# A change to a kernel

A Trainium2 kernel in Tile. Each change is traced through the code before it is run; then its result is given, and at the end why.

## The inputs

From the reference program:

~~~python
D_MODEL = 1024
BATCH = 1
SEQ = 128
DEPTH = 2
DEC_BATCH = 1
DEC_SEQ = 1024
PAST_LEN = 128
GRID_W = 64
HD = 64
SCALE = 1.0 / math.sqrt(HD)
BLK = 128
H_A = 8
KV_A = 2
G_A = H_A // KV_A
WINDOW = 128
D_A = H_A * HD
D_LRU = 512
LRU_BLOCKS = 8
LRU_BW = D_LRU // LRU_BLOCKS
CONV_W = 4
LRU_C = 8.0
H_C = 4
DV_C = 2 * HD
D_C = H_C * DV_C
N_BRANCH = 3
ROPE_BASE = 10000.0
ROPE_FREQS = HD // 4
EPS = 1e-6
SPLIT_SIZES = (D_A, KV_A * HD, KV_A * HD, D_A,
               D_LRU, D_LRU,
               H_C * 2 * HD, H_C * 2 * HD, D_C, D_C,
               N_BRANCH * D_MODEL)
IN_COLS = sum(SPLIT_SIZES)
kernel_name = "hybrid_dit_swa_rglru_diffattn_step"
~~~

The reference program's inputs, by name, type and shape:

~~~text
x_prompt: float32 [1, 128, 1024]
x_sample: float32 [1, 1024, 1024]
cache_a_k: float32 [1, 2, 128, 2, 64]
cache_a_v: float32 [1, 2, 128, 2, 64]
cache_c_k: float32 [1, 2, 128, 4, 2, 64]
cache_c_v: float32 [1, 2, 128, 4, 128]
state_lru: float32 [1, 2, 2, 512]
c: float32 [1, 1024]
c_ctx: float32 [1024]
norm_g: float32 [2, 1024]
mod_w: float32 [2, 1024, 3072]
mod_b: float32 [2, 3072]
w_in: float32 [2, 1024, 7424]
qn_a: float32 [2, 64]
kn_a: float32 [2, 64]
sink_a: float32 [2, 8]
conv_w: float32 [2, 4, 512]
conv_b: float32 [2, 512]
lru_wa: float32 [2, 2, 8, 64, 64]
lru_ba: float32 [2, 2, 512]
lru_wx: float32 [2, 2, 8, 64, 64]
lru_bx: float32 [2, 2, 512]
lru_lam: float32 [2, 2, 512]
qn_c: float32 [2, 64]
kn_c: float32 [2, 64]
lam_q1: float32 [2, 64]
lam_k1: float32 [2, 64]
lam_q2: float32 [2, 64]
lam_k2: float32 [2, 64]
subln_c: float32 [2, 128]
w_br_a: float32 [2, 512, 1024]
w_br_b: float32 [2, 512, 1024]
w_br_c: float32 [2, 512, 1024]
w_out: float32 [2, 1024, 1024]
~~~

## The kernel

This version passes the check below. Parts that the changes do not touch are left out, as marked.

~~~python
import math
from contextlib import ExitStack
import numpy as np
import concourse.bass as bass
import concourse.tile as tile
from concourse import mybir
from concourse._compat import with_exitstack
F32 = mybir.dt.float32
F32R = mybir.dt.float32r
I32 = mybir.dt.int32
AF = mybir.ActivationFunctionType
ALU = mybir.AluOpType
AX = mybir.AxisListType
DM = 1024
DEPTH = 2
NTOK = 1152
NT = 9
KT = 8
EPS = 1e-6
NEG = -1.0e30
HPO = 2000
TPO = 1500
MLAG = 1
LAG2 = (7, 8)
NLAG = 3
LRU0 = 4
NMOD = 8
MODW = (0, 2, 4, 6, 8)
WUK = 1
XPOS = 1
XT = 'EDT'
XT3 = 'ET'
BGQ = (2, 2, 2, 3, 2, 1)
BG0 = (6, 2, 2, 1, 1, 0)
BGA = (3, 2, 2, 2, 2, 2)
RINGS = {"S": 26, "P": 7, "T": 2, "Q": 2, "W": 7, "D": 3, "E": 2, "cx": 1, "tab": 1}
CQA, CKA, CVA, CGA, CXB, CGB, CQC, CKC, CVC, CGC, CMG = (
    0, 512, 640, 768, 1280, 1792, 2304, 2816, 3328, 3840, 4352)
R_NG, R_MB, R_CW, R_CB, R_BA, R_BX, R_LM, R_ST, R_SL = 0, 8, 32, 48, 52, 60, 68, 76, 84
@with_exitstack
def hybrid_dit_kernel(ctx, tc, I, O):
    nc = tc.nc
    PSUM = bass.MemoryType.PSUM
    big = ctx.enter_context(tc.tile_pool(name="big", bufs=1))
    psp = ctx.enter_context(tc.tile_pool(name="ps", bufs=1, space=PSUM))
    drp = ctx.enter_context(tc.tile_pool(name="dr", bufs=1, space=bass.MemoryType.DRAM))
    PSB = {"s": 4, "t": 3, "o": 1}
    def ps(tag, *shape):
        return psp.tile([128] + list(shape), F32, tag=tag, name="ps_" + tag, bufs=PSB[tag])
    def tl(tag, *shape, bufs=1):
        return big.tile([128] + list(shape), F32, tag=tag, name=tag, bufs=bufs)
    def al(tag, name, *shape):
        return big.tile([128] + list(shape), F32, tag=tag, name=name, bufs=RINGS[tag])
    def r(ap):
        return ap.bitcast(F32R)
    def bc(ap, axis, n):
        sl = [slice(None)] * axis + [None]
        ap = ap[tuple(sl)]
        shp = list(ap.shape)
        shp[axis] = n
        return ap.to_broadcast(shp)
    V, A, Pq, T = nc.vector, nc.scalar, nc.gpsimd, nc.tensor
    def dma(out, in_):
        nc.sync.dma_start(out=out, in_=in_)
    def acopy(out, in_, scale=1.0):
        A.activation(out=out, in_=in_, func=AF.Copy, scale=scale)
    def tt(e, out, a, b, op):
        e.tensor_tensor(out=out, in0=a, in1=b, op=op)
    def ts(e, out, a, s1, op0, s2=None, op1=None):
        if op1 is None:
            e.tensor_scalar(out=out, in0=a, scalar1=s1, scalar2=None, op0=op0)
        else:
            e.tensor_scalar(out=out, in0=a, scalar1=s1, scalar2=s2, op0=op0, op1=op1)
    def stt(out, a, s, b, op0, op1):
        V.scalar_tensor_tensor(out=out, in0=a, scalar=s, in1=b, op0=op0, op1=op1)
    ident = tl("ident", 128)
    one = tl("one", 1)
    xres = drp.tile([NT, 128, DM], F32, name="xres")
    osp = [drp.tile([4, 128, NTOK], F32, name=f"osp{b}") for b in range(3)]
    xsp, gsp = (drp.tile([4, 128, NTOK], F32, name=n) for n in ("xsp", "gsp"))
    ysp = drp.tile([8, 128, NTOK], F32, name="ysp")
    V.memset(one, 1.0)
    def rsqrt(x, n, scale, eps=None):
        o = tl("rsq", 4, 12, bufs=3)
        ms, y, h, t = (o[:, i, 0:n] for i in range(4))
        if eps is None:
            ts(V, ms, x, scale, ALU.mult, EPS, ALU.add)
        else:
            stt(ms, x, scale, eps, ALU.mult, ALU.add)
        ts(V, y.bitcast(I32), ms.bitcast(I32), 1, ALU.logical_shift_right)
        ts(V, y.bitcast(I32), y.bitcast(I32), -1.0, ALU.mult, float(0x5F3759DF), ALU.add)
        ts(V, h, ms, -0.5, ALU.mult)
        for _ in range(3):
            tt(V, t, y, y, ALU.mult)
            tt(V, t, t, h, ALU.mult)
            stt(y, t, 1.5, y, ALU.add, ALU.mult)
        return y
    def split(hi, lo, raw, eh="A", el="P"):
        if eh == "A":
            acopy(r(hi), raw)
        else:
            V.tensor_copy(r(hi), raw)
        tt(Pq if el == "P" else V, r(lo), raw, hi, ALU.subtract)
    def ws_load(wcols, kt):
        raw = al("W", "wsraw", kt, 128)
        wcols(raw)
        hi, lo = al("W", "wsh", kt, 128), al("W", "wsl", kt, 128)
        split(hi, lo, raw)
        return hi, lo
    def w_in_cols(l, c0):
        def f(lo):
            dma(lo, I["w_in"][l, :, c0:c0 + 128].rearrange("(k p) n -> p k n", p=128))
        return f
    def mm3(out, lh, ll, rh, rl, first, last):
        T.matmul(out=out, lhsT=r(lh), rhs=r(rh), start=first, stop=False)
        T.matmul(out=out, lhsT=r(lh), rhs=r(rl), start=False, stop=False)
        T.matmul(out=out, lhsT=r(ll), rhs=r(rh), start=False, stop=last)
    class Lay:
        pass
    def hchunk(L, c, k):
        return L.hh[k][:, 3 * c:3 * c + 3, :], L.hl[k][:, 3 * c:3 * c + 3, :]
    def ws_chunk(L, hi, lo, c):
        p = ps("s", 384)
        for k in range(KT):
            a, b = hchunk(L, c, k)
            mm3(p, hi[:, k, :], lo[:, k, :], a, b, k == 0, k == KT - 1)
        return p
    def ws_gemm(L, wcols, consume):
        hi, lo = ws_load(wcols, KT)
        for c in range(3):
            consume(c, ws_chunk(L, hi, lo, c))
    def layer_vectors(l):
        D = Ls[l].D = Lay()
        D.l = l
        rows = al("E", "rows", 128)
        V.memset(rows, 0.0)
        D.cols = tl("cols", 128, bufs=2)
        D.modt = tl("modt", 24, 2, bufs=2)
        D.gs = tl("gs", 2, 8, bufs=2)
        for n, (r0, ap) in enumerate((
                (R_NG, I["norm_g"][l].rearrange("(k n) -> k n", n=128)),
                (R_MB, I["mod_b"][l].rearrange("(k n) -> k n", n=128)),
                (R_CW, I["conv_w"][l].rearrange("j (k n) -> (j k) n", n=128)),
                (R_CB, I["conv_b"][l].rearrange("(k n) -> k n", n=128)),
                (R_BA, I["lru_ba"][l].rearrange("d (k n) -> (d k) n", n=128)),
                (R_BX, I["lru_bx"][l].rearrange("d (k n) -> (d k) n", n=128)),
                (R_LM, I["lru_lam"][l].rearrange("d (k n) -> (d k) n", n=128)),
                (R_ST, I["state_lru"][0, l].rearrange("d (k n) -> (d k) n", n=128)),
                (R_SL, I["subln_c"][l:l + 1, :]))):
            dma(rows[r0:r0 + ap.shape[0], :], ap)
            if n % 2:
                yield
        p = ps("t", 128)
        T.transpose(p, rows, ident)
        V.tensor_copy(D.cols, p)
        yield
    def layer_scalars(D):
        l, cols = D.l, D.cols
# ... lines 159 to 161 left out
        for i, nm in enumerate(("lam_q1", "lam_k1", "lam_q2", "lam_k2")):
            dma(lt[:, i, :], I[nm][l:l + 1, :].to_broadcast([128, 64]))
        lt2 = lt.rearrange("p (a b) d -> p a b d", a=2)
        pr = raw[:, 256:384].rearrange("p (i d) -> p i d", d=64)
# ... lines 166 to 170 left out
        ts(V, lamc[:, 3:4], lamc[:, 3:4], -lam_init, ALU.add)
        sink, sink8, sub1 = tl("sink", 8, bufs=2), tl("sink8", 8, bufs=2), tl("sub1", 1, bufs=2)
        hba, hbx, kcol, nkcol = (tl(n, 8, bufs=2) for n in ("hba", "hbx", "kcol", "nkcol"))
        D.sink, D.sink8, D.sub1, D.hba, D.hbx, D.kcol, D.nkcol = sink, sink8, sub1, hba, hbx, kcol, nkcol
        D.fin = tl("fin", 8)
        dma(sink, I["sink_a"][l:l + 1, :].to_broadcast([128, 8]))
        ts(V, sink8, sink, 8.0, ALU.mult)
        ts(V, sub1, cols[:, R_SL:R_SL + 1], 0.5 * (1.0 - lam_init), ALU.mult)
        ts(V, hba, cols[:, R_BA:R_BA + 8], 0.5, ALU.mult)
        ts(V, hbx, cols[:, R_BX:R_BX + 8], 0.5, ALU.mult)
# ... lines 181 to 189 left out
        NS = 9
# ... lines 191 to 200 left out
    def silu_c():
# ... lines 202 to 204 left out
        dma(rows[8:16, :], I["c_ctx"].rearrange("(k n) -> k n", n=128))
        p = ps("t", 128)
        T.transpose(p, rows, ident)
        cv, th, sc = tl("cv", 2, 8), tl("thc", 2, 8), tl("sc", 8, 2)
        V.tensor_copy(cv.rearrange("p s k -> p (s k)"), p[:, 0:16])
# ... lines 210 to 213 left out
    def mod_rows(D, b0, n):
        pr = ps("s", 128 * n)[0:2, :]
        for k0 in range(0, KT, 2):
            w = al("S", "modw", 2, 128 * n)
# ... lines 218 to 220 left out
            if k < KT - 1:
                yield
        row = al("D", "mrow", 128 * n)[0:2, :]
        acopy(row, pr)
        p = ps("t", n, 2)
        for b in range(n):
            T.transpose(p[:, b, :], row[:, 128 * b:128 * b + 128], ident[0:2, 0:2])
        for s in range(2):
            tt(V, D.modt[:, b0:b0 + n, s], p[:, :, s], D.cols[:, R_MB + b0:R_MB + b0 + n], ALU.add)
        yield
    def mod_gs(D, k0, k1):
        for s in range(2):
            stt(D.gs[:, s, k0:k1], D.modt[:, 8 + k0:8 + k1, s], 1.0, D.cols[:, R_NG + k0:R_NG + k1],
                ALU.add, ALU.mult)
    def alloc_h(L, old=()):
        hs = [t.rearrange("p (t n) -> p t n", n=128) for t in old]
        hs += [al("S", "h", 9, 128) for _ in range(2 * KT - len(hs))]
        L.hh, L.hl = hs[0::2], hs[1::2]
    def to_h(L, c, k, xn, tags):
        D = L.D
        p = ps(tags[k % len(tags)], 3, 128)
        for t in range(3):
            T.transpose(p[:, t, :], xn(t, k), ident)
        for (t0, t1, s) in (((0, 1, 1), (1, 3, 0)) if c == 0 else ((0, 3, 0),)):
            if k % 4 == 3:
# ... lines 246 to 251 left out
    def load_unit_consts(L):
        l = L.l
        tab = tl("tab", 20, 64)
        L.cos, L.sin, L.gain = tab[:, 0:8], tab[:, 8:16], tab[:, 16:20]
        dma(L.cos, I["ropecos"].rearrange("(i p) n -> p i n", p=128))
        dma(L.sin, I["ropesin"].rearrange("(i p) n -> p i n", p=128))
        for i, nm in enumerate(("qn_c", "kn_c", "qn_a", "kn_a")):
            dma(L.gain[:, i, :], I[nm][l:l + 1, :].to_broadcast([128, 64]))
    def load_wu(L, groups, early=False):
        src = I["w_in"][L.l].rearrange("(k p) n -> p k n", p=128)
        raws, w = [], []
        def conv(raw):
            m = raw.shape[1]
            hi, lo = al("W", "uwh", m, 384), al("W", "uwl", m, 384)
            split(hi, lo, raw, "A", "P")
            return [(hi[:, j, :], lo[:, j, :]) for j in range(m)]
        for k0 in (0, 3, 6):
            m = min(3, KT - k0)
            raw = al("W", "wuraw", m, 384)
            for g, c0 in enumerate(groups):
                dma(raw[:, :, 128 * g:128 * g + 128], src[:, k0:k0 + m, c0:c0 + 128])
            raws.append(raw)
            if not early:
                w += conv(raws.pop())
        for raw in raws:
            w += conv(raw)
        return w
    def tok_gemm(L, i, w):
        p = ps("s", 384)
        for k in range(KT):
            mm3(p, L.hh[k][:, i, :], L.hl[k][:, i, :], w[k][0], w[k][1], k == 0, k == KT - 1)
        return p
    def qk_rows(L, i0, pss, gains, dsts, eng=None):
        Pe = eng or Pq
        nt, nh = len(pss), 2 * len(gains)
        raw, tmp = al("D", "qkraw", nt, nh, 64), al("D", "qktmp", nt, nh, 64)
        rs = tl("qkss", 12, bufs=2)[:, 0:nt * nh]
        f2 = lambda ap: ap.rearrange("p t h d -> p (t h) d")
        for t in range(nt):
            acopy(raw[:, t, :, :], pss[t][:, 0:64 * nh].rearrange("p (h d) -> p h d", d=64))
        A.activation(out=tmp, in_=raw, func=AF.Square)
        V.tensor_reduce(out=rs, in_=f2(tmp), axis=AX.X, op=ALU.add)
        y = rsqrt(rs, nt * nh, 1.0 / 64)
        tt(V, f2(raw), f2(raw), bc(y, 2, 64), ALU.mult)
        g0 = 0
        while g0 < len(gains):
            g1 = g0
            while g1 < len(gains) and gains[g1] == gains[g0]:
                g1 += 1
            hs = slice(2 * g0, 2 * g1)
            g = L.gain[:, gains[g0], :][:, None, None, :].to_broadcast([128, nt, 2 * (g1 - g0), 64])
            tt(Pe, raw[:, :, hs, :], raw[:, :, hs, :], g, ALU.mult)
            g0 = g1
        t0 = 1 if i0 == 0 else 0
        n = nt - t0
        b0 = i0 + t0 - 1
        ra = raw.rearrange("p t h (a s f) -> p t h a s f", a=2, s=2)
        ta = tmp.rearrange("p t h (a s f) -> p t h a s f", a=2, s=2)
        sa = L.sin.rearrange("p i (a s f) -> p i a s f", a=2, s=2)
        for t in range(t0, nt):
            for s in range(2):
                sinb = sa[:, i0 + t - 1, None, :, s, :].to_broadcast([128, nh, 2, 16])
                tt(Pe, ta[:, t, :, :, s, :], ra[:, t, :, :, 1 - s, :], sinb, ALU.mult)
        cosb = L.cos[:, b0:b0 + n, None, :].to_broadcast([128, n, nh, 64])
        tt(Pe, raw[:, t0:nt, :, :], raw[:, t0:nt, :, :], cosb, ALU.mult)
        for g, dst in enumerate(dsts):
            hs = slice(2 * g, 2 * g + 2)
            if dst is None:
                dst = raw[:, :, hs, :]
            elif t0:
                Pe.tensor_copy(dst[:, 0, :, :], raw[:, 0, hs, :])
            tt(Pe, dst[:, t0:nt, :, :], raw[:, t0:nt, hs, :], tmp[:, t0:nt, hs, :], ALU.add)
        return raw
    def put_k(d0, d1, p):
        lo, up = slice(0, 64), slice(64, 128)
        acopy(r(d0[lo]), p[lo])
        acopy(r(d1[up]), p[up])
        tt(V, r(d0[up]), p[lo], d0[lo], ALU.subtract)
        tt(V, r(d1[lo]), p[up], d1[up], ALU.subtract)
    def q_conv(src, nb):
        e = al("E", "qdup", nb, 2, 64)
        V.tensor_copy(e[:, :, 0, :], src)
        acopy(e[:, :, 1, :], src)
        q = al("Q", "qhl", 2, nb, 128)
        p = ps("t", nb, 128)
        for b in range(nb):
            T.transpose(p[:, b, :], e[:, b, :, :].rearrange("p s d -> p (s d)"), ident)
        acopy(r(q[:, 0]), p)
        tt(V, r(q[:, 1]), p, q[:, 0], ALU.subtract)
        return q
    def gate_silu(L, c0, put):
        gate = al("S", "gate", NTOK)
        def f(c, p):
            t = al("D", "gt", 384)
            A.activation(out=t, in_=p, func=AF.Tanh, scale=0.5)
            stt(gate[:, c * 384:(c + 1) * 384], t, 1.0, p, ALU.add, ALU.mult)
        hi, lo = ws_load(w_in_cols(L.l, c0), KT)
        put(gate)
        for c in range(3):
            f(c, ws_chunk(L, hi, lo, c))
            yield
    class Unit:
        pass
    def c_groups(h):
        return [CQC + 128 * h, CKC + 128 * h, CVC + 128 * h]
    def qkv_gemm(L, u, w, gains, okey, oval, eng=None):
        u.q, u.kr, u.vr = al("S", "uq", 9, 2, 64), al("S", "ukr", 9, 2, 64), al("S", "uvr", 9, 128)
        for i0 in range(0, 9, 3):
            pss = []
            for t in range(3):
                p = tok_gemm(L, i0 + t, w)
                acopy(u.vr[:, i0 + t, :], p[:, 256:384])
                pss.append(p)
                if t < 2:
                    yield
            ii = slice(i0, i0 + 3)
            qk_rows(L, i0, pss, gains, [u.q[:, ii, :, :], u.kr[:, ii, :, :]], eng)
            if i0 == 0:
                dma(okey, u.kr[:, 0, :, :])
                dma(oval, u.vr[:, 0, :])
            yield
    def k_conv(u, cache, kdst):
        kc = al("E", "kc", 128)
        dma(kc, cache)
        kt = lambda i: u.kr[:, i, :, :].rearrange("p h d -> p (h d)")
        for c in range(3):
            p = ps("t", 3, 128)
            for t in range(3):
                b = 3 * c + t
                T.transpose(p[:, t, :], kt(b + 1) if b < 8 else kc, ident)
            for d0, d1, s, n in kdst(3 * c, 3):
                put_k(d0, d1, p[:, s:s + n, :])
        p = ps("t", 128)
        T.transpose(p, kt(0), ident)
        u.x = al("cx", "xkv", 4, 128)
        u.xk = [u.x[:, 0], u.x[:, 1]]
# ... lines 388 to 401 left out
    def c_kconv(L, u, h):
        u.k = [al("S", "ck", 9, 128) for _ in range(2)]
        k_conv(u, I["cache_c_k"][0, L.l, :, h, :, :].rearrange("t m d -> t (m d)"),
               lambda b0, n: [(u.k[0][:, b0:b0 + n, :], u.k[1][:, b0:b0 + n, :], 0, n)])
    def c_probs(L, u, i, q, t):
        sm = tl("csm", 16, bufs=3)
# ... lines 408 to 411 left out
        for mp in range(2):
            S = al("P", "P", 1152)
            Ss.append(S)
            qh, ql = r(q[:, 0, 2 * t + mp, :]), r(q[:, 1, 2 * t + mp, :])
            for c in range(3 if i else 1):
                n = 384 if i else 128
                kk = r(u.k[mp][:, 3 * c:3 * c + 3, :] if i else u.xk[mp])
                p = ps("s", n)
                T.matmul(out=p, lhsT=qh, rhs=kk, start=True, stop=False)
                T.matmul(out=p, lhsT=ql, rhs=kk, start=False, stop=True)
                V.tensor_scalar(out=S[:, n * c:n * c + n], in0=p, scalar1=1.0, scalar2=NEG,
                                op0=ALU.mult, op1=ALU.max, accum_out=mx[:, mp, c:c + 1])
# ... lines 424 to 430 left out
        for mp, acc in ((1, l1), (0, l0)):
            A.activation(out=Ss[mp][:, 0:n], in_=Ss[mp][:, 0:n], func=AF.Exp, scale=0.125,
                         bias=nm[:, mp:mp + 1], accum_out=acc)
        V.reciprocal(al_, l1)
        stt(al_, l0, L.D.lamc[:, 3:4], al_, ALU.mult, ALU.mult)
        stt(Ss[0][:, 0:n], Ss[1][:, 0:n], al_, Ss[0][:, 0:n], ALU.mult, ALU.add)
        return Ss[0]
    def c_pv(L, u, tiles, Ps):
        w = 128 * len(tiles)
        nb = 1 if tiles[0] == 0 else 9
        po = ps("o", w)
        for b0 in range(0, nb, 2):
            n = min(2, nb - b0)
            p = ps("t", n, w)
            for b in range(n):
                for j, Pm in enumerate(Ps):
                    T.transpose(p[:, b, j * 128:(j + 1) * 128], Pm[:, (b0 + b) * 128:(b0 + b + 1) * 128], ident)
            pt = al("T", "PT", 2, n, w)
            th, tlo = pt[:, 0], pt[:, 1]
            acopy(r(th), p)
            tt(V, r(tlo), p, th, ALU.subtract)
            for b in range(n):
                kb = b0 + b
                vh, vl = u.xv if nb == 1 else (u.v[0][:, kb, :], u.v[1][:, kb, :])
                mm3(po, vh, vl, th[:, b, :], tlo[:, b, :], kb == 0, kb == nb - 1)
        acopy(u.o[:, tiles[0] * 128:tiles[0] * 128 + w], po)
    def c_finish(L, u, h):
        sq = al("T", "sq", 1152)
        A.activation(out=sq, in_=u.o, func=AF.Square)
        p = ps("t", 9)
        for i in range(9):
            T.matmul(out=p[:, i:i + 1], lhsT=sq[:, i * 128:(i + 1) * 128], rhs=one, start=True, stop=True)
        e2 = tl("e2", 9)
        stt(e2, u.l0, EPS, u.l0, ALU.mult, ALU.mult)
        y = rsqrt(p, 9, 1.0 / 128, e2)
        for c in range(3):
            pb = ps("t", 3, 128)
            for t in range(3):
                i = 3 * c + t
                T.matmul(out=pb[:, t, :], lhsT=y[:, i:i + 1].to_broadcast([128, 128]), rhs=ident, start=True, stop=True)
            oc = u.o[:, c * 384:(c + 1) * 384].rearrange("p (t n) -> p t n", t=3)
            stt(oc, oc, L.D.sub1, pb, ALU.mult, ALU.mult)
            tt(Pq, u.o[:, c * 384:(c + 1) * 384], u.o[:, c * 384:(c + 1) * 384],
               u.gate[:, c * 384:(c + 1) * 384], ALU.mult)
        dma(osp[2][h], u.o)
    KROW = ((0, 1, 8, 2, 3, 8, 4, 5, 6), (5, 6, 7, 8))
    WIN = ((0, 0, 3, 2), (0, 0, 4, 0), (0, 1, 4, 0), (0, 3, 4, 0),
           (0, 4, 4, 0), (0, 5, 4, 4), (1, 0, 4, 5), (1, 1, 3, 0))
    def a_kconv(L):
        l, u = L.l, L.ua
        t1 = [al("S", "ak", 9, 128) for _ in range(2)]
        t2 = al("S", "ak2", 2, 4, 128)
        u.k = [(t1[kv], t2[:, kv]) for kv in range(2)]
        def kdst(b0, n):
            out = []
            for row in range(2):
                pos = 0
                while pos < len(KROW[row]):
                    b = KROW[row][pos]
                    if not b0 <= b < b0 + n:
                        pos += 1
                        continue
                    m = 1
                    while b + m < b0 + n and KROW[row][pos + m:pos + m + 1] == (b + m,):
                        m += 1
                    out.append((u.k[0][row][:, pos:pos + m, :], u.k[1][row][:, pos:pos + m, :], b - b0, m))
                    pos += m
            return out
        k_conv(u, I["cache_a_k"][0, l].rearrange("t m d -> t (m d)"), kdst)
    def a_gemm2(L):
        u, w = L.ua, L.wu2
        u.qs = [u.q] + [al("S", "aq", 9, 2, 64) for _ in range(3)]
        for i0 in range(0, 9, 2):
            n = min(2, 9 - i0)
            pss = []
            for t in range(n):
                pss.append(tok_gemm(L, i0 + t, w))
                if t < n - 1:
                    yield
            qk_rows(L, i0, pss, (2, 2, 2), [u.qs[g][:, i0:i0 + n, :, :] for g in (1, 2, 3)])
            yield
    def a_probs(L, g, tiles, q):
        u = L.ua
# ... lines 514 to 517 left out
        for t, i in enumerate(tiles):
# ... lines 519 to 523 left out
            for j in range(2):
                b = 2 * t + j
                S = S2[:, j, 0:n]
                Ps.append(S)
                p = ps("s", n)
                kk = r(u.k[kv][row][:, k0:k0 + nb, :] if i else u.xk[kv])
                T.matmul(out=p, lhsT=r(q[:, 0, b, :]), rhs=kk, start=True, stop=False)
                T.matmul(out=p, lhsT=r(q[:, 1, b, :]), rhs=kk, start=False, stop=True)
                if m0 is None:
                    V.tensor_scalar(out=S, in0=p, scalar1=1.0, scalar2=NEG, op0=ALU.mult, op1=ALU.max,
                                    accum_out=mx[:, b:b + 1])
                else:
                    V.tensor_tensor_reduce(out=S, in0=p, in1=L.mask[:, m0:m0 + nb, :].rearrange("p a b -> p (a b)"),
                                           op0=ALU.add, op1=ALU.max, scale=1.0, scalar=NEG, accum_out=mx[:, b:b + 1])
        two = lambda ap: ap[:, 2 * g:2 * g + 2][:, None, :].to_broadcast([128, nt, 2])
        tj = lambda ap: ap.rearrange("p (t j) -> p t j", j=2)
        tt(V, tj(mx), tj(mx), two(L.D.sink8), ALU.max)
        ts(V, nm, mx, -0.125, ALU.mult)
        tt(V, tj(es), tj(nm), two(L.D.sink), ALU.add)
        A.activation(out=es, in_=es, func=AF.Exp)
        for b, S in enumerate(Ps):
# ... lines 545 to 547 left out
        for b, S in enumerate(Ps):
            if b < 2:
                acopy(S, S, scale=rc[:, b:b + 1])
            else:
                ts(V, S, S, rc[:, b:b + 1], ALU.mult)
        return Ps
    def a_pv(L, g, tiles, Ps, Oa):
        u = L.ua
        kv, nt = g // 2, len(tiles)
        po = ps("o", nt, 2, 128)
        for t, i in enumerate(tiles):
            if i == 0:
# ... lines 560 to 563 left out
            for b0 in range(0, len(vs), 2):
                n = min(2, len(vs) - b0)
                p = ps("t", n, 256)
                for b in range(n):
                    for j in range(2):
                        T.transpose(p[:, b, 128 * j:128 * j + 128],
                                    Ps[2 * t + j][:, (b0 + b) * 128:(b0 + b + 1) * 128], ident)
                pt = al("T", "PT", 2, n, 256)
                th, tlo = pt[:, 0], pt[:, 1]
                acopy(r(th), p)
                tt(V, r(tlo), p, th, ALU.subtract)
                for b in range(n):
                    kb = b0 + b
                    for k, x in enumerate((th, tlo)):
                        T.matmul(out=po[:, t, :, :], lhsT=r(vs[kb]), rhs=r(x[:, b, :]), start=kb + k == 0,
                                 stop=k == 1 and kb == len(vs) - 1)
        i = tiles[0]
        for j in range(2):
            h0, h1 = slice(64 * j, 64 * j + 64), slice(64 - 64 * j, 128 - 64 * j)
            oj = Oa[h0, i * 128:(i + nt) * 128].rearrange("p (t n) -> p t n", t=nt)
            acopy(oj, po[h1, :, j, :], scale=0.5)
            stt(oj, po[h0, :, j, :], 0.5, oj, ALU.mult, ALU.add)
    def a_finish(L, g, Oa):
        for c in range(3):
            s = slice(384 * c, 384 * c + 384)
            tt(Pq, Oa[:, s], Oa[:, s], L.gates[g][:, s], ALU.mult)
        dma(osp[0][g], Oa)
    GR = ((0,), (1, 2), (3, 4), (5, 6), (7, 8))
    def unit_phase(L):
        l = L.l
        a_groups = [CQA, CKA, CVA]
        pend = None
        done = None
        def flush():
            nonlocal pend, done
            d, done = done, None
            if pend:
                pend()
                pend = None
            if d:
                d()
        def start(h):
            u = Unit()
            if h < 4:
                L.units.append(u)
                return qkv_gemm(L, u, L.wu, (0, 1), O["nck"][0, l, :, h, :, :], O["ncv"][0, l, :, h, :],
                                V if h == 0 else None)
            L.ua = u
            return qkv_gemm(L, u, L.wu, (2, 3), O["nak"][0, l], O["nav"][0, l].rearrange("t v d -> t (v d)"))
        def background():
            for h in range(4):
                L.wu = load_wu(L, c_groups(h + 1) if h < 3 else a_groups)
                yield from start(h + 1)
                yield from gate_silu(L, CGC + 128 * h, lambda gate, u=L.units[h]: setattr(u, "gate", gate))
            L.wu2 = load_wu(L, [CQA + 128, CQA + 256, CQA + 384])
            yield from a_gemm2(L)
            for g in range(4):
                yield from gate_silu(L, CGA + 128 * g, L.gates.append)
                if g:
                    yield from lru_x(L, g - 1)
            yield from lru_x(L, 3)
        def step(n):
            for _ in range(n):
                next(bg, None)
        def fg(f, *args):
            with tc.high_priority(offset=HPO):
                return f(*args)
        for _ in start(0):
            pass
        bg = background()
        step(BG0[0])
        fg(c_kconv, L, L.units[0], 0)
        for h in range(4):
            u = L.units[h]
            u.l0 = tl("l0", 9, bufs=2)
            qn = BGQ if h else BG0
            if h:
                step(qn[0])
            fg(v_conv, u, I["cache_c_v"][0, l, :, h, :])
            for g, tiles in enumerate(GR):
                n = len(tiles)
                q = fg(q_conv, u.q[:, tiles[0]:tiles[0] + n, :, :].rearrange("p t m d -> p (t m) d"), 2 * n)
                Ps = [fg(c_probs, L, u, tiles[0], q, 0)]
                fg(flush)
                if n == 2:
                    Ps.append(fg(c_probs, L, u, tiles[1], q, 1))
                def pend(u=u, tiles=tiles, Ps=Ps, h=h, g=g):
                    if g == 0:
                        u.o = al("P", "O", 1152)
                    c_pv(L, u, tiles, Ps)
                    if g == 4:
                        nonlocal done
                        done = lambda: c_finish(L, u, h)
                step(qn[g + 1])
            if h < 3:
# ... lines 659 to 661 left out
        u = L.ua
        fg(v_conv, u, I["cache_a_v"][0, l].rearrange("t v d -> t (v d)"), True)
        fg(flush)
        L.mask = al("P", "mask", 9, 128)
        dma(L.mask, I["mask"].rearrange("p (a b) -> p a b", a=9))
        step(BGA[0])
        for g in range(4):
            for n, tiles in enumerate(GR):
# ... lines 670 to 672 left out
                fg(flush)
                def pend(g=g, n=n, tiles=tiles, Ps=Ps):
                    if n == 0:
                        L.Oa = al("P", "Oa", 1152)
                    a_pv(L, g, tiles, Ps, L.Oa)
                    if n == 4:
                        nonlocal done
                        done = lambda o=L.Oa: a_finish(L, g, o)
                step(BGA[n + 1])
        fg(flush)
        fg(flush)
        for _ in bg:
            pass
    def lru_x(L, ct):
        def fx(c, p):
            t = al("D", "xt", 384)
            acopy(t, p)
            dma(xsp[ct][:, 384 * c:384 * c + 384], t)
        def fg(c, p):
            d = al("D", "gxt", 2, 384)
            t, g = d[:, 0], d[:, 1]
            A.activation(out=t, in_=p, func=AF.Tanh, scale=0.5)
            stt(g, t, 1.0, p, ALU.add, ALU.mult)
            dma(gsp[ct][:, 384 * c:384 * c + 384], g)
        for f, c0 in ((fx, CXB), (fg, CGB)):
            hi, lo = ws_load(w_in_cols(L.l, c0 + 128 * ct), KT)
            for c in range(3):
                f(c, ws_chunk(L, hi, lo, c))
                yield
    def lru(L, ct):
        l, D = L.l, L.D
        cols, fin = D.cols, D.fin
        PIECES = ((0, 128), (128, 640), (640, NTOK))
        x = al("T", "lx", NTOK)
        dma(x, xsp[ct])
        wr = al("W", "gwraw", 4, 128)
        w = al("W", "gw", 2, 4, 128)
        wh, wl = w[:, 0], w[:, 1]
        Pq.memset(wr, 0.0)
        for k, nm in enumerate(("lru_wa", "lru_wx")):
            for b in range(2):
                s = slice(64 * b, 64 * b + 64)
                dma(wr[s, 2 * k:2 * k + 2, s], I[nm][l, :, 2 * ct + b, :, :].rearrange("d c e -> c d e"))
        split(wh, wl, wr)
        yield
        cw = lambda j: cols[:, R_CW + 4 * j + ct:R_CW + 4 * j + ct + 1]
        u = al("T", "lu", NTOK)
        A.activation(out=u, in_=x, func=AF.Identity, scale=cw(2), bias=cols[:, R_CB + ct:R_CB + ct + 1])
        uhl = {}
        def parts(c):
            uhl[c] = al("D", "luhl", 2, 384)
            split(uhl[c][:, 0, :], uhl[c][:, 1, :], u[:, 384 * c:384 * c + 384])
        for a0, a1 in PIECES:
            e0, e1 = (0, 128) if a0 == 0 else (128, NTOK)
            for j in (0, 1, 3):
                t0, t1 = max(a0, e0 + 2 - j), min(a1, e1 + 2 - j)
                stt(u[:, t0:t1], x[:, t0 + j - 2:t1 + j - 2], cw(j), u[:, t0:t1], ALU.mult, ALU.add)
            if a0:
                parts(0 if a0 == 128 else 1)
                yield
        yield
        ra = [al("P", "lr", NTOK) for _ in range(2)]
        ri = [al("P", "li", NTOK) for _ in range(2)]
        for c in range(3):
            s = slice(384 * c, 384 * c + 384)
            for d in range(2):
                for k, (dst, hb) in enumerate(((ra, D.hba), (ri, D.hbx))):
                    p = ps("t", 384)
                    m = 2 * k + d
                    mm3(p, wh[:, m, :], wl[:, m, :], uhl[c][:, 0, :], uhl[c][:, 1, :], True, True)
# ... lines 743 to 792 left out
    def recurrence(L):
        for ct in range(4):
            yield from lru(L, ct)
        for k in range(4):
            load_o(L, 1, (k,))
            yield
# ... lines 799 to 801 left out
        def load(i):
            (D, b0, n), k0, k1 = seq[i]
            ws[i] = al(tag, "modw", k1 - k0, 128 * n)
            dma(ws[i], I["mod_w"][D.l, k0 * 128:k1 * 128, b0 * 128:(b0 + n) * 128].rearrange("(k p) n -> p k n", p=128))
        def sums(D, b0, n, acc):
            p = ps("t", n, 2)
            for b in range(n):
                for s in range(2):
                    T.matmul(out=p[:, b, s:s + 1], lhsT=acc[:, s, b * 128:(b + 1) * 128], rhs=one,
                             start=True, stop=True)
            for s in range(2):
                tt(V, D.modt[:, b0:b0 + n, s], p[:, :, s], D.cols[:, R_MB + b0:R_MB + b0 + n], ALU.add)
# ... lines 814 to 816 left out
        pend = None
        for i, ((D, b0, n), k0, k1) in enumerate(seq):
# ... lines 819 to 839 left out
    def state_out(L):
        p = ps("t", 128)
        T.transpose(p[0:8, :], L.D.fin, ident)
        so = al("D", "so", 128)
        V.tensor_copy(so[0:8, :], p[0:8, :])
        dma(O["nst"][0, L.l].rearrange("d (k n) -> (d k) n", n=128), so[0:8, :])
    OTAG = {2: "SSSSSSSS", 0: "PPPSSSSS", 1: "SSSSSPPP"}
    def load_o(L, br, ks=range(4)):
        for k in ks:
            hi, lo = al(OTAG[br][2 * k], "oh", NTOK), al(OTAG[br][2 * k + 1], "ol", NTOK)
            L.o[br].append((hi, lo))
            dma(lo, osp[br][k])
            acopy(r(hi), lo)
            tt(V if k % 2 else Pq, r(lo), lo, hi, ALU.subtract)
    def wbr_cols(l, br, j):
        nm = ("w_br_a", "w_br_b", "w_br_c")[br]
        cs = slice(j * 128, (j + 1) * 128)
        def f(lo):
            dma(lo, I[nm][l, :, cs].rearrange("(k p) n -> p k n", p=128))
        return f
    YSPL = ("PP", "PP", "SS", "SS", "SS", "SS", "SS", "SS")
    def tail_merge(L, br, j, c, mw, m):
        p = ws_chunk(L, mw[0], mw[1], c)
        A.activation(out=m, in_=p, func=AF.Tanh, scale=0.5)
    def tail_branch(L, order, j, c, ohl, wb, m):
        p2 = ps("so"[(j + c) % 2], 384)
        cs = slice(c * 384, (c + 1) * 384)
# ... lines 867 to 879 left out
    def y_tile(L, order, j):
        L.yr[j] = al("tab" if (order, j) == (2, 7) else "Q", "yr", NTOK)
        if order:
            dma(L.yr[j], ysp[j])
    def wbr_load(L, br, j):
        raw = al("W", "wbraw", 4, 128)
        wbr_cols(L.l, br, j)(raw)
        wb = al("W", "wb", 2, 4, 128)
        split(wb[:, 0], wb[:, 1], raw)
        return wb
    MTAG = {7: ("E", "E", "cx"), 8: ("D", "E", "E"), 9: ("cx", "E", "E")}
# ... lines 891 to 897 left out
            def branch(c=c, m=m):
                tail_branch(L, order, j, c, L.o[br], wb, m)
# ... lines 900 to 905 left out
    def y_split(L, j, c):
        if c == 0:
            L.y.append((al(YSPL[j][0], "yh", NTOK), al(YSPL[j][1], "yl", NTOK)))
        yh, yl = L.y[j]
        s = slice(384 * c, 384 * c + 384)
        split(yh[:, s], yl[:, s], L.yr[j][:, s], "A", "P" if (j + c) % 3 == 0 and j < 6 else "V")
    def tail_last(L, br):
        ms = [al("D", "mg2", 2, 384) for _ in range(3)]
        m = lambda j, c: ms[(3 * (j - 6) + c) // 2][:, (3 * (j - 6) + c) % 2, :]
        wbs = {}
        for j in (6, 7):
            mw = ws_load(w_in_cols(L.l, CMG + 1024 * br + 128 * j), KT)
            for c in range(3):
                tail_merge(L, br, j, c, mw, m(j, c))
                if L.late:
                    L.late.pop(0)()
        for j in (6, 7):
            wbs[j] = wbr_load(L, br, j)
# ... lines 924 to 927 left out
    def gate_rows(D, q4, dst):
        for s in range(2):
            p = ps("t", 2, 128)
            for k in range(2):
                T.matmul(out=p[:, k, :], lhsT=D.modt[:, 16 + 2 * q4 + k, s:s + 1].to_broadcast([128, 128]),
                         rhs=ident, start=True, stop=True)
            acopy(dst[:, s, :], p.rearrange("p k n -> p (k n)"), scale=0.5)
    def x_in(l, i):
        if l:
            return xres[i]
        return I["x_prompt"][0] if i == 0 else I["x_sample"][0, (i - 1) * 128:i * 128, :]
    def load_wo(L, q4, tag):
        w = []
        for k0 in (0, 4):
            raw = al("W", "woraw", 4, 256)
            dma(raw, I["w_out"][L.l, k0 * 128:(k0 + 4) * 128, q4 * 256:(q4 + 1) * 256]
                .rearrange("(k p) n -> p k n", p=128))
            hi, lo = al(tag, "woh", 4, 256), al(tag, "wol", 4, 256)
            split(hi, lo, raw, "V", "P")
            w += [(hi[:, j, :], lo[:, j, :]) for j in range(4)]
        return w
    def w_out_phase(L, Ln):
# ... lines 950 to 955 left out
        for q4 in range(4):
            cs = slice(q4 * 256, (q4 + 1) * 256)
            if q4 < 3:
                wq.append(load_wo(L, q4 + 1, wtag[q4 + 1]))
            w = wq[q4]
            gr = al("cx", "gr", 2, 256)
# ... lines 962 to 965 left out
            if q4 == 3 and Ln is not None:
                for _ in mods:
                    pass
                mod_gs(Ln.D, 0, 8)
                alloc_h(Ln, [t for j in range(2, 6) for t in L.y[j]])
            for i in range(9):
                if i in MODW:
                    next(mods, None)
                tags = XT3 if q4 == 3 and Ln is not None else XT
                xt = al(tags[i % len(tags)], "xt", 2, 256)
                x, tm = xt[:, 0], xt[:, 1]
                dma(x, x_in(l, i)[:, cs])
                p = ps("s", 256)
                ii = slice(i * 128, (i + 1) * 128)
                for k in range(8):
                    mm3(p, L.y[k][0][:, ii], L.y[k][1][:, ii], w[k][0], w[k][1], k == 0, k == 7)
# ... lines 982 to 984 left out
                if Ln is None:
                    dst = O["yp"][0] if i == 0 else O["ys"][0, (i - 1) * 128:i * 128, :]
                    dma(dst[:, cs], x)
                    continue
                dma(xres[i][:, cs], x)
                if q4 == 0:
                    if i == 0:
                        Ln.ssq = tl("ssq", 9, 4)
                A.activation(out=tm, in_=x, func=AF.Square, accum_out=Ln.ssq[:, i, q4:q4 + 1])
                if q4 == 3:
                    if i % 3 == 0:
                        xl = al("S", "xlast", 3, 256)
                        xas = []
                    xa = al("D", "xhead", 768)
                    xas.append(xa)
                    dma(xa, xres[i][:, 0:768])
                    A.activation(out=xl[:, i % 3, :], in_=x, func=AF.Copy)
                    if i % 3 == 2:
                        tot = Ln.ssq[:, i - 2:i + 1, :]
                        tt(V, tot[:, :, 0:2], tot[:, :, 0:2], tot[:, :, 2:4], ALU.add)
                        tt(V, tot[:, :, 0], tot[:, :, 0], tot[:, :, 1], ALU.add)
                        y = rsqrt(tot[:, :, 0], 3, 1.0 / DM)
                        for t in range(3):
                            ts(V, xas[t], xas[t], y[:, t:t + 1], ALU.mult)
                        tt(V, xl, xl, bc(y, 2, 256), ALU.mult)
                        def xn(t, k, xas=xas, xl=xl):
                            if k < 6:
                                return xas[t][:, k * 128:(k + 1) * 128]
                            return xl[:, t, (k - 6) * 128:(k - 5) * 128]
                        for k in range(KT):
                            to_h(Ln, i // 3, k, xn, "t")
    Ls = []
    for l in range(DEPTH):
        L = Lay()
        L.l = l
        L.yr, L.ssq, L.units, L.y, L.gates, L.late = [None] * 8, [], [], [], [], []
        L.o = {br: [] for br in range(3)}
        Ls.append(L)
    def drive(*gens):
        for g in gens:
            next(g, None)
    L = Ls[0]
    dma(ident, I["ident"])
    sc = silu_c()
    vec = layer_vectors(0)
    next(vec)
    xs = {}
    def load_x(i):
        xs[i] = al("S", "x0", 1024)
        dma(xs[i], x_in(0, i))
    xq = al("T", "xsq", 1024)
    def norm_x(c):
        ss = tl("ssq0", 4, bufs=3)
        for t in range(3):
            A.activation(out=xq, in_=xs[3 * c + t], func=AF.Square, accum_out=ss[:, t:t + 1])
        y = rsqrt(ss[:, 0:3], 3, 1.0 / DM)
        for t in range(3):
            ts(V, xs[3 * c + t], xs[3 * c + t], y[:, t:t + 1], ALU.mult)
    for n, b0 in enumerate((0, 8, 4, 12)):
        g = mod_rows(L.D, b0, 4)
        for _ in range(3):
            drive(vec, g)
        for _ in vec:
            pass
        drive(g)
        if n == XPOS:
# ... lines 1051 to 1053 left out
        if n == WUK:
            L.wu = load_wu(L, c_groups(0), True)
    mod_gs(L.D, 0, 4)
    mod_gs(L.D, 4, 8)
# ... lines 1058 to 1062 left out
    for c in range(3):
        if c:
            norm_x(c)
        for k in range(KT):
            to_h(L, c, k, lambda t, kk, c=c: xs[3 * c + t][:, kk * 128:(kk + 1) * 128], "t")
    for l in range(DEPTH):
        L = Ls[l]
        L.mods = [(L.D, 16, 3), (L.D, 19, 3), (L.D, 22, 2)] if l == 0 else []
        layer_scalars(L.D)
        if l + 1 < DEPTH:
            for _ in layer_vectors(l + 1):
                pass
            Dn = Ls[l + 1].D
            L.mods += [(Dn, b, 3) for b in range(0, 24, 3)]
        unit_phase(L)
        steps = [(2, 0, j) for j in range(8)] + [(0, 1, j) for j in range(8)] + [(1, 2, j) for j in range(6)]
        def side():
            L.recd = False
            yield from recurrence(L)
            L.recd = True
            yield from mod_side(L.mods[:NMOD], "T", "tab")
        L.rec = side()
        for n, (br, order, j) in enumerate(steps):
            with tc.high_priority(offset=TPO):
                if n == 0:
                    load_o(L, 2)
                    for _ in range(LRU0):
                        next(L.rec, None)
                if n == 7:
                    load_o(L, 0)
                tail_step(L, n, br, order, j, NLAG if n in LAG2 else MLAG)
        with tc.high_priority(offset=TPO):
            for _ in L.rec:
                pass
        tail_last(L, 1)
        w_out_phase(L, Ls[l + 1] if l + 1 < DEPTH else None)
_INS = ['x_prompt', 'x_sample', 'cache_a_k', 'cache_a_v', 'cache_c_k', 'cache_c_v', 'state_lru',
        'c', 'c_ctx', 'norm_g', 'mod_w', 'mod_b', 'w_in', 'qn_a', 'kn_a', 'sink_a', 'conv_w', 'conv_b',
        'lru_wa', 'lru_ba', 'lru_wx', 'lru_bx', 'lru_lam', 'qn_c', 'kn_c', 'lam_q1', 'lam_k1',
        'lam_q2', 'lam_k2', 'subln_c', 'w_br_a', 'w_br_b', 'w_br_c', 'w_out']
_OUTS = [('yp', (1, 128, 1024)), ('ys', (1, 1024, 1024)), ('nak', (1, 2, 128, 2, 64)), ('nav', (1, 2, 128, 2, 64)),
         ('nck', (1, 2, 128, 4, 2, 64)), ('ncv', (1, 2, 128, 4, 128)), ('nst', (1, 2, 2, 512))]
def _consts():
    f = np.float32
    T = 1024
    row = np.repeat(np.arange(T // 64), 64).astype(f)
    col = np.tile(np.arange(64), T // 64).astype(f)
# ... lines 1110 to 1119 left out
    mask = np.concatenate([left, z, z, right, z, left, z, right, z], 1).astype(f)
    return {"ident": np.eye(128, dtype=f), "ropecos": cos, "ropesin": sin, "mask": mask}
def kernel(**inputs):
    import concourse.bacc as _bacc
    from concourse.bass_utils import run_bass_kernel_spmd as _run
    nc = _bacc.Bacc("TRN2", target_bir_lowering=False, num_devices=1, dynamic_dma_scratch_size=1024)
    arrays, I, Od = {}, {}, {}
    src = {n: np.ascontiguousarray(inputs[n]) for n in _INS}
    src.update(_consts())
    for name, a in src.items():
        arrays[f"in_{name}_dram"] = a
        I[name] = nc.dram_tensor(f"in_{name}_dram", a.shape, mybir.dt.from_np(a.dtype), kind="ExternalInput").ap()
    for i, (name, shape) in enumerate(_OUTS):
        Od[name] = nc.dram_tensor(f"out_{i}_dram", shape, F32, kind="ExternalOutput").ap()
    with tile.TileContext(nc, schedule_with_timeline_sim=True) as tc:
        hybrid_dit_kernel(tc, I, Od)
    res = _run(nc, [arrays], core_ids=[0])
    return tuple(res.results[0][f"out_{i}_dram"] for i in range(len(_OUTS)))
~~~

## The check

Each version is built for the chip and then run in the instruction-level simulator with its race detector on. The run must end, and the outputs must be finite and agree with the reference within bounds. A version can fail by a data race, a semaphore race, a deadlock, NaN or inf, wrong values, a read of memory that it has not written, or a refusal by the build. The simulator fills memory that was never written with NaN and refuses most reads of bytes that still belong to an earlier tile. Tile gives a tile its slot at its first write; tiles of one tag take their slots in the order in which the code first writes them, while other ready work may be reordered; a deadlock over slots is found when the kernel is built.

## Change 1, to the kernel above

~~~diff
--- before.py
+++ after.py
@@ -20,6 +20,7 @@
 NEG = -1.0e30
 HPO = 2000
 TPO = 1500
+NPO = 300
 MLAG = 1
 LAG2 = (7, 8)
 NLAG = 3
@@ -76,6 +77,7 @@
     ident = tl("ident", 128)
     one = tl("one", 1)
     xres = drp.tile([NT, 128, DM], F32, name="xres")
+    ybd = drp.tile([4 * DEPTH, NT, 128], F32, name="ybd")
     osp = [drp.tile([4, 128, NTOK], F32, name=f"osp{b}") for b in range(3)]
     xsp, gsp = (drp.tile([4, 128, NTOK], F32, name=n) for n in ("xsp", "gsp"))
     ysp = drp.tile([8, 128, NTOK], F32, name="ysp")
@@ -119,11 +121,15 @@
         pass
     def hchunk(L, c, k):
         return L.hh[k][:, 3 * c:3 * c + 3, :], L.hl[k][:, 3 * c:3 * c + 3, :]
+    def between(L):
+        if L.small:
+            L.small.pop(0)()
     def ws_chunk(L, hi, lo, c):
         p = ps("s", 384)
         for k in range(KT):
             a, b = hchunk(L, c, k)
             mm3(p, hi[:, k, :], lo[:, k, :], a, b, k == 0, k == KT - 1)
+            between(L)
         return p
     def ws_gemm(L, wcols, consume):
         hi, lo = ws_load(wcols, KT)
@@ -280,6 +286,7 @@
         p = ps("s", 384)
         for k in range(KT):
             mm3(p, L.hh[k][:, i, :], L.hl[k][:, i, :], w[k][0], w[k][1], k == 0, k == KT - 1)
+            between(L)
         return p
     def qk_rows(L, i0, pss, gains, dsts, eng=None):
         Pe = eng or Pq
@@ -455,24 +462,36 @@
                 mm3(po, vh, vl, th[:, b, :], tlo[:, b, :], kb == 0, kb == nb - 1)
         acopy(u.o[:, tiles[0] * 128:tiles[0] * 128 + w], po)
     def c_finish(L, u, h):
-        sq = al("T", "sq", 1152)
+        sq = al("S", "sq", NTOK)
         A.activation(out=sq, in_=u.o, func=AF.Square)
         p = ps("t", 9)
+        def total(i):
+            T.matmul(out=p[:, i:i + 1], lhsT=sq[:, i * 128:(i + 1) * 128], rhs=one, start=True, stop=True)
         for i in range(9):
-            T.matmul(out=p[:, i:i + 1], lhsT=sq[:, i * 128:(i + 1) * 128], rhs=one, start=True, stop=True)
+            L.small.append(lambda i=i: total(i))
+        yield
+        while L.small:
+            between(L)
         e2 = tl("e2", 9)
         stt(e2, u.l0, EPS, u.l0, ALU.mult, ALU.mult)
         y = rsqrt(p, 9, 1.0 / 128, e2)
+        yd = ybd[4 * L.l + h]
+        def turn():
+            p = ps("t", 128)
+            T.transpose(p[0:9, :], y, ident)
+            acopy(sq[0:9, 0:128], p[0:9, :])
+            dma(yd, sq[0:9, 0:128])
+            dma(sq.rearrange("p (t n) -> p t n", n=128), yd[None].to_broadcast([128, 9, 128]))
+        L.small += [lambda: None, lambda: None, lambda: None, turn]
+        yield
+        while L.small:
+            between(L)
         for c in range(3):
-            pb = ps("t", 3, 128)
-            for t in range(3):
-                i = 3 * c + t
-                T.matmul(out=pb[:, t, :], lhsT=y[:, i:i + 1].to_broadcast([128, 128]), rhs=ident, start=True, stop=True)
-            oc = u.o[:, c * 384:(c + 1) * 384].rearrange("p (t n) -> p t n", t=3)
-            stt(oc, oc, L.D.sub1, pb, ALU.mult, ALU.mult)
-            tt(Pq, u.o[:, c * 384:(c + 1) * 384], u.o[:, c * 384:(c + 1) * 384],
-               u.gate[:, c * 384:(c + 1) * 384], ALU.mult)
+            cs = slice(384 * c, 384 * c + 384)
+            stt(u.o[:, cs], u.o[:, cs], L.D.sub1, sq[:, cs], ALU.mult, ALU.mult)
+            tt(Pq, u.o[:, cs], u.o[:, cs], u.gate[:, cs], ALU.mult)
         dma(osp[2][h], u.o)
+        yield
     KROW = ((0, 1, 8, 2, 3, 8, 4, 5, 6), (5, 6, 7, 8))
     WIN = ((0, 0, 3, 2), (0, 0, 4, 0), (0, 1, 4, 0), (0, 3, 4, 0),
            (0, 4, 4, 0), (0, 5, 4, 4), (1, 0, 4, 5), (1, 1, 3, 0))
@@ -594,14 +613,18 @@
         a_groups = [CQA, CKA, CVA]
         pend = None
         done = None
+        fin = iter(())
         def flush():
-            nonlocal pend, done
+            nonlocal pend, done, fin
             d, done = done, None
             if pend:
                 pend()
                 pend = None
             if d:
-                d()
+                for _ in fin:
+                    pass
+                fin = d() or iter(())
+                next(fin, None)
         def start(h):
             u = Unit()
             if h < 4:
@@ -625,6 +648,8 @@
         def step(n):
             for _ in range(n):
                 next(bg, None)
+                with tc.high_priority(offset=NPO):
+                    next(fin, None)
         def fg(f, *args):
             with tc.high_priority(offset=HPO):
                 return f(*args)
@@ -1019,6 +1044,7 @@
         L.l = l
         L.yr, L.ssq, L.units, L.y, L.gates, L.late = [None] * 8, [], [], [], [], []
         L.o = {br: [] for br in range(3)}
+        L.small = []
         Ls.append(L)
     def drive(*gens):
         for g in gens:
~~~

### Trace

1. The hunks, in order.
   - `NPO = 300` is a new priority offset.
   - `ybd` is a DRAM tile `[8, 9, 128]`, indexed `4 * L.l + h`, so 0 to 7.
   - `between(L)` pops one closure from `L.small`. It is called after each k in `ws_chunk` and `tok_gemm`, eight times per call.
   - `c_finish` becomes a generator. `sq` moves from tag "T" to tag "S" and lives across yields. The nine sums are spread through a GEMM. The `pb` broadcasts become transpose, copy, DMA to `ybd` and a broadcast DMA back into `sq`.
   - `flush` drains the old `fin`, makes the new one and advances it once.
   - `step` advances `fin` after each `next(bg, None)`.
   - `L.small = []` is set per layer.

2. Do the sums all run before `rsqrt(p, ...)`?
   - The first `next(fin)` writes `sq`, names `p` and appends nine closures.
   - One `tok_gemm` pops eight. The following `next(fin, None)` resumes at `while L.small: between(L)` and pops the ninth, so p columns 0 to 8 are written before `rsqrt` reads them.
   - `p = ps("t", 9)` is in another bank than the "s" accumulator, so `start=True` there clears no bits of the open group. The PSUM page limits a clear to the bank written. This closes.

3. Is `y` intact when `turn` reads it?
   - `y` sits in the "rsq" ring of 3. `L.small` then holds three empty closures and `turn`.
   - The next `bg` step calls `tok_gemm` first, and `turn` is popped after k = 3. `qk_rows`, with its own `rsqrt`, comes only after the GEMM. No newer "rsq" tile intervenes.
   - Otherwise Tile would hold the slot for the pending reader. Closed.

4. Shapes and values.
   - `T.transpose(p[0:9, :], y, ident)` takes [128, 9] to [9, 128]. `acopy` moves PSUM to SBUF on ScalarE, and the DMA touches only SBUF and DRAM.
   - `ybd` row i, column n holds y for token 128i + n. The broadcast read gives every partition all 1152 values, which matches the old `pb[:, t, :]` for each feature partition.
   - The write to `yd` and the read back are accesses of one Tile tensor. So are the read of `sq[0:9, 0:128]` and the later overwrite of `sq`. Tile tracks both pairs and emits the waits. Closed.

5. Generator control.
   - `a_finish` returns None, so `d() or iter(())` is legal.
   - For h = 0 to 2, `done` is set at g = 0 of the next head and `c_finish` starts at the g = 1 flush. `BGQ[2] = 2` gives two steps: the first reaches `rsqrt` and appends `turn`, the second applies the gate and stores `osp[2][h]`.
   - For h = 3, `done` is set by the `fg(flush)` after `v_conv`. `c_finish` starts at the flush of g = 0, n = 0 in the A loop, and `BGA[1] = 2` finishes it. No closure is lost.

6. Does `sq` fit in "S", which has 26 slots, in the C heads? At g = 1 of head h + 1 the live tiles are:
   - 16 halves of `h`;
   - the current `uq` (1) and `ck` (2);
   - the two V halves, on the assumption that they are in "S". `v_conv` is left out, but `c_pv` reads `u.v[0]` and `u.v[1]`, each with 9 blocks;
   - the old gate (1);
   - the next unit's `uq`, `ukr`, `uvr` (3). `background` yields nine times per unit, and four steps have run.

   That is 25, and `sq` makes 26. The new gate is first written at the tenth step of the head, after `sq` dies in the sixth. This fits exactly.

7. Does `sq` fit at its last use, h = 3? That finish runs in the A phase. `step(BGA[0])` has run three steps of `a_gemm2`. Its second step calls `qk_rows`, which first writes the three `aq` tiles. The live "S" tiles at the n = 0 flush are:
   - `h`: 16, needed by later GEMMs and by the tail;
   - `u.qs`: 4. `qs[0]` is still read by `q_conv` for n = 1 to 4;
   - `ak`: 2, and `ak2`: 1;
   - V of the A branch: `a_pv` uses 128-column operands that carry both parts of one kv head (it adds the two partition halves), so two tiles of 9 × 128 for two kv heads;
   - `gate` of unit 3: 1, read by `c_finish` itself.

   The sum is 16 + 4 + 3 + 2 + 1 = 26, the whole ring. `sq` is the 27th.

8. Is that sum consistent with the passing code? There `sq` was in "T", so this moment held exactly 26. At `a_gemm2`'s end gate 0 replaces unit 3's gate, again giving 26. Neither exceeds `RINGS["S"] = 26`. The tag of V is unseen. "P" is a poor home for it, since `mask`, `Oa` and the probability tiles already crowd its 7 slots.

9. Could a slot free itself while `sq` waits?
   - Unit 3's gate is released only after the `tt(Pq, ...)` in `c_finish`, which needs `sq`.
   - `qs[0]` is released after `q_conv` at n = 4. That call, and those at n = 1 to 3, take a PSUM tile `ps("t", nb, 128)`.
   - `total(0)`, first writer of the `c_finish` tile `p` of tag "t", stands earlier in the code, inside `step(BGA[1])`. It reads `sq`.
   - Tiles of one tag are first written in code order, so the later "t" tiles cannot be written before `total(0)`.
   - The tiles `ak`, `ak2` and V are read until the last A group, and `aq` for g = 1 to 3, later still.

   So `sq` waits for a slot, `total(0)` waits for `sq`, the transposes of `q_conv` at n = 1 and 2 wait for the "t" order and so keep their `qdup` tiles in the two "E" slots, and `qs[0]` waits for the copies of `q_conv` at n = 3 and 4, which need an "E" slot. The cycle closes. The old code had no such link, as "T" slots come back after each `PT` is consumed.

10. Remaining place: `ws_chunk` called from the tail phase. `L.small` is empty by then, since `fin` drains in `step` or at a later `flush`. `between` does nothing there.

11. Weighing. The arithmetic, the DRAM round trip and the generator order hold. The one fault followed through is the slot count of "S" in the A phase, with 27 wanted of 26, and the code order of "t" keeps a slot from freeing. It depends on the unseen V tiles occupying two "S" slots; if they hold fewer, the change would be clean. The forecast is a deadlock over slots, found at the build.

Verdict before the run: it deadlocks (chance of passing: 37 in 100).

### Result

The version deadlocked.

~~~text
DeadlockException: Deadlock detected!
Tile wsh_6345 (needed by I-6347, InstActivation from kernel.py::67) is waiting for a slot of tag 'W' of pool 'big' (bufs=7); all of that tag's slots are held by uwh_5624, uwh_5632, uwh_5640, uwl_5625, uwl_5633, uwl_5641, wsraw_6343.
Tile qdup_6245 (needed by I-6247, InstActivation from kernel.py::67) is waiting for a slot of tag 'E' of pool 'big' (bufs=2); all of that tag's slots are held by qdup_5904, qdup_6043.
Tile sq_5783 (needed by I-5784, InstActivation from kernel.py::466) is waiting for a slot of tag 'S' of pool 'big' (bufs=26); all of that tag's slots are held by ak2_5477, ak_5475, ak_5476, aq_5644, aq_5645, aq_5646, gate_5238, h_284, h_285, h_286, h_287, h_288, h_289, h_290, h_291, h_292, h_293, h_294, h_295, h_296, h_297, h_298, h_299, uq_4372, uv_5535, uv_5536.
If the tiles on a line above must be live at the same time, raise bufs= for their tag or give some of them another tag.
  line 1160, in kernel: with tile.TileContext(nc, schedule_with_timeline_sim=True) as tc:
~~~

## Trying a fix

Steps 7 and 9 found this: `sq_5783` waits for tag 'S', whose 26 slots the message assigns to sixteen `h`, four query tiles, `ak` twice, `ak2`, `uv_5535`, `uv_5536` and `gate_5238`. Only head 3 needs another home; "T" holds no tile across its two steps.

~~~diff
--- before.py
+++ after.py
@@ -463,5 +463,5 @@
         acopy(u.o[:, tiles[0] * 128:tiles[0] * 128 + w], po)
     def c_finish(L, u, h):
-        sq = al("S", "sq", NTOK)
+        sq = al("T" if h == 3 else "S", "sq", NTOK)
         A.activation(out=sq, in_=u.o, func=AF.Square)
         p = ps("t", 9)
~~~

Head 3 starts its finish with no unread `PT` left in the code and ends it within `step(BGA[1])`, before the next `a_pv` names one. So one of the two "T" slots suffices and "S" stays at 26. Heads 0 to 2 keep their exact count of 26, which the first layer's build got past. The remaining risk is a fault in the broadcast through `ybd` or in layer 1 that the deadlock hid; the trace found none, so a pass is likely. Chance of passing: 86 in 100.

The patched version passed the check.

The run confirms that with head 3's `sq` in "T" the build passes, with "S" still at 26 for heads 0 to 2; the patched version was not run on a chip. The patch cures the fault. It gives up the move off "T" for head 3, so one of the two slots is held across two steps. Keeping every head's `sq` in "T" appears to fit the printed code too, though no run shows it, and it takes back more of the change.

## Why change 1 failed

The rule is the builder's: tiles of one tag are first written in code order, and a slot frees only after its tile's last use, read or write. A tile can therefore wait for a slot whose holders are released only by work that stands behind that tile's own readers. Before the change `al("T", "sq", 1152)` protected these lines, because "T" tiles return without any work that comes after `sq`.

On a chip. The build stops while the instructions are being ordered, so no program exists and nothing reaches a chip.

The trace in hindsight. The forecast was right, by the true cause; steps 7 and 9 decided it.

One detail in step 9 is false: "The tiles `ak`, `ak2` and V are read until the last A group". `u.k = [(t1[kv], t2[:, kv]) for kv in range(2)]` gives one `ak` to kv 0, and `kv, nt = g // 2, len(tiles)` in `a_pv`, a mapping that `a_probs` likely shares though its own line is left out, makes g = 1 its last group. If one V tile serves each kv head, as step 7 has it, the first V tile likewise ends at g = 1. The words "later still" for the `aq` tiles also go too far: each serves one group's queries, so none outlives the last A group. All these tiles still outlive the point of the stall, so the cycle stands.

The two V tiles of step 7 rested on the left-out `v_conv`; `uv_5535` and `uv_5536` settle their number and tag. The A loop's `q_conv` call is also left out. Step 6's exact 26 for heads 0 to 2 is consistent with the patched version, which keeps "S" there. Its "`background` yields nine times per unit" is false: `qkv_gemm` yields nine times and `gate_silu` three more, so twelve; the new gate is still first written at the tenth step.

To carry over. When a scratch tile moves to another slot ring and lives across yields, count that ring's live tiles at every call, the last one included, where the next phase's tiles may already be written. Where the count exceeds the ring, check whether some holder can be released without the new tile's readers. Its release can depend on them through data, or through the first-write order of another tag.
